# A change to a kernel

A Trainium2 kernel in Tile. Each change is traced through the code before it is run; then its result is given, and at the end why.

## The inputs

From the reference program:

~~~python
D_MODEL = 1024
BATCH = 1
SEQ = 1024
DEPTH = 2
DEC_BATCH = 1
DEC_SEQ = 64
PAST_LEN = 512
CHUNK = 64
N_MIXERS = 2
N_ATTN_LAYERS = (DEPTH + 1) // 2
N_SSM_LAYERS = DEPTH // 2
N_HEADS = 16
N_KV_HEADS = 4
HEAD_DIM = D_MODEL // N_HEADS
Q_PER_KV = N_HEADS // N_KV_HEADS
QKV_DIM = (N_HEADS + 2 * N_KV_HEADS) * HEAD_DIM
ROT_DIM = HEAD_DIM // 4
ROPE_THETA = 500000.0
WINDOW = 128
BAND_CHUNKS = WINDOW // CHUNK
GROUP_SIZE = 16
N_GROUPS = D_MODEL // GROUP_SIZE
STATE_DIM = 64
D_FF = 2816
CONV_WIDTH = 3
NORM_EPS = 1e-6
NEG_INF = -1e30
kernel_name = 'swa_sink_s5_convffn_stream_step'
_drawn_inputs = setup_inputs
def setup_inputs(seed: int = 0) -> dict:
    key = jax.random.key(seed)
    ks = iter(jax.random.split(key, 40))
    f32 = jnp.float32
    def nrm(shape, scale=1.0):
        return jax.random.normal(next(ks), shape, f32) * scale
    na, ns = N_ATTN_LAYERS, N_SSM_LAYERS
    win_rows = min(WINDOW, PAST_LEN)
    lam_im = jnp.pi * jnp.arange(STATE_DIM, dtype=f32)[None, None, :] + nrm((ns, N_GROUPS, STATE_DIM), 0.01)
    return {
        'x_prompt': nrm((BATCH, SEQ, D_MODEL)),
        'x_sample': nrm((DEC_BATCH, DEC_SEQ, D_MODEL)),
        'cache_k': nrm((na, DEC_BATCH, win_rows, N_KV_HEADS, HEAD_DIM)),
        'cache_v': nrm((na, DEC_BATCH, win_rows, N_KV_HEADS, HEAD_DIM)),
        'state_ssm_re': nrm((ns, DEC_BATCH, N_GROUPS, STATE_DIM), 0.5),
        'state_ssm_im': nrm((ns, DEC_BATCH, N_GROUPS, STATE_DIM), 0.5),
        'cache_conv': nrm((DEPTH, DEC_BATCH, CONV_WIDTH - 1, 2 * D_FF)),
        'g_pre_mix': 1.0 + nrm((DEPTH, D_MODEL), 0.05),
        'g_post_mix': 1.0 + nrm((DEPTH, D_MODEL), 0.05),
        'g_pre_ffn': 1.0 + nrm((DEPTH, D_MODEL), 0.05),
        'g_post_ffn': 1.0 + nrm((DEPTH, D_MODEL), 0.05),
        'w_qkv': nrm((na, D_MODEL, QKV_DIM), D_MODEL ** -0.5),
        'b_qkv': nrm((na, QKV_DIM), 0.02),
        'attn_sinks': nrm((na, N_HEADS), 0.5),
        'w_o': nrm((na, D_MODEL, D_MODEL), D_MODEL ** -0.5),
        'b_o': nrm((na, D_MODEL), 0.02),
        'ssm_lam_re': -0.5 + nrm((ns, N_GROUPS, STATE_DIM), 0.01),
        'ssm_lam_im': lam_im,
        'ssm_log_dt': jax.random.uniform(next(ks), (ns, N_GROUPS), f32, math.log(1e-3), math.log(1e-1)),
        'ssm_b_re': nrm((ns, N_GROUPS, STATE_DIM, GROUP_SIZE), (2 * GROUP_SIZE) ** -0.5),
        'ssm_b_im': nrm((ns, N_GROUPS, STATE_DIM, GROUP_SIZE), (2 * GROUP_SIZE) ** -0.5),
        'ssm_c_re': nrm((ns, N_GROUPS, GROUP_SIZE, STATE_DIM), (2 * STATE_DIM) ** -0.5),
        'ssm_c_im': nrm((ns, N_GROUPS, GROUP_SIZE, STATE_DIM), (2 * STATE_DIM) ** -0.5),
        'ssm_d': nrm((ns, D_MODEL)),
        'w_glu': nrm((ns, D_MODEL, 2 * D_MODEL), D_MODEL ** -0.5),
        'b_glu': nrm((ns, 2 * D_MODEL), 0.02),
        'w_up': nrm((DEPTH, D_MODEL, 2 * D_FF), D_MODEL ** -0.5),
        'conv_w': nrm((DEPTH, CONV_WIDTH, 2 * D_FF), CONV_WIDTH ** -0.5),
        'conv_b': nrm((DEPTH, 2 * D_FF), 0.02),
        'w_down': nrm((DEPTH, D_FF, D_MODEL), D_FF ** -0.5),
    }
def setup_inputs(seed=0):
    import zlib
    import numpy as np
    out = dict(_drawn_inputs(seed))
    spreads = {}
    factors = {'attn_sinks': 8.0, 'ssm_lam_re': 15.91, 'b_glu': 3.101}
    for name, (base, spread) in spreads.items():
        noise = np.random.default_rng([zlib.crc32(name.encode()), seed]).standard_normal(out[name].shape)
        drawn = base * np.exp(spread * noise) if base else spread * noise
        out[name] = jnp.asarray(drawn.astype(out[name].dtype))
    for name, factor in factors.items():
        out[name] = (out[name] * factor).astype(out[name].dtype)
    return out
~~~

## The kernel

This version passes the check below. Parts that the changes do not touch are left out, as marked.

~~~python
import os
import math
from contextlib import ExitStack
import concourse.bass as bass
import concourse.tile as tile
from concourse import mybir
from concourse._compat import with_exitstack
F32 = mybir.dt.float32
F32R = mybir.dt.float32r
I32 = mybir.dt.int32
AF = mybir.ActivationFunctionType
ALU = mybir.AluOpType
AX = mybir.AxisListType
P = 128
D = 1024
KD = 8
SEQ, DEC, PAST = 1024, 64, 512
T = SEQ + DEC
BLK = [(0, 384), (384, 384), (768, 320)]
DFF = 2816
KF = DFF // P
MAGIC = 0x5F3759DF
AHEAD = 2
NC_ = 137
OBC, OCC, OTB = 128, 320, 576
PRM = 852
class Core:
    def __init__(self, ctx, tc, a):
        self.ctx, self.tc, self.nc, self.a = ctx, tc, tc.nc, a
        nc = self.nc
        pool = lambda n, **k: ctx.enter_context(tc.tile_pool(name=n, bufs=1, **k))
# ... lines 32 to 42 left out
        self.wts = pool("wts")
        self.blk = pool("blk")
        self.yp = pool("yp")
        self.tmp = pool("tmp")
        self.small = pool("small")
        self.ps = pool("ps", space=bass.MemoryType.PSUM)
        self.dram = pool("dr", space=bass.MemoryType.DRAM)
        jp = self.col_minus_row()
        self.ident = self.const.tile([P, P], F32, name="ident")
        nc.vector.tensor_scalar(self.ident, jp, 0.0, None, op0=ALU.is_equal)
        self.ones = self.const.tile([P, 1], F32, name="ones")
        nc.vector.memset(self.ones, 1.0 / D)
        pp = a["pp"]
        self.pp = self.const.tile([P, pp.shape[1]], F32, name="ppt")
        nc.gpsimd.dma_start(self.pp, pp)
        self.nsnk = self.const.tile([P, 8], F32, name="nsnk")
        nc.vector.tensor_scalar(self.nsnk, self.pp[:, PPO["snk"]:PPO["snk"] + 8], -1.0, None, op0=ALU.mult)
    def col_minus_row(self):
        jp = self.t4([P, P], "jp", I32)
        self.nc.gpsimd.iota(jp, pattern=[[1, P]], base=0, channel_multiplier=-1)
        return jp
    def bt(self, pool, b, name, dt=F32):
        n = BLK[b][1]
        if b < 2:
            return pool.tile([P, KD, n], dt, name=name, tag=pool.name + "A", bufs=4 if pool is self.blk else 2)
        return pool.tile([P, KD, n], dt, name=name, tag=pool.name + "B", bufs=2 if pool is self.blk else 1)
    def t4(self, shape, name, dt=F32):
        return self.tmp.tile(shape, dt, name=name, tag="t4", bufs=4)
    def big(self, shape, name, dt=F32R):
        return self.wts.tile(shape, dt, name=name, tag="big", bufs=6)
    def pt(self, shape, name):
        return self.prep.tile(shape, F32, name=name, tag="pt", bufs=4)
    def mm_ps(self, name="mm"):
        return self.ps.tile([P, 512], F32, name=name, tag="mm", bufs=6)
    def sm_ps(self, name="sm"):
        return self.ps.tile([P, 512], F32, name=name, tag="sm", bufs=2)
    @staticmethod
    def staged(units, lag=1):
        live = []
        for u in units + [None] * 8:
            if u is not None:
                live.append(u)
            for v in list(reversed(live)):
                if next(v, StopIteration) is StopIteration:
                    live.remove(v)
    @staticmethod
    def tail_order(n, k):
        return [(m, b) for m in range(n - k) for b in range(3)] + [(m, b) for b in range(3) for m in range(n - k, n)]
    def unit(self, src):
        while len(self.wsrc) and len(self.ready) < 1 + AHEAD:
            x = self.wsrc.pop(0)
            self.ready.append((x, self.load_unit(x)))
        x, w = self.ready.pop(0)
        assert x is src or x == src, "order of use"
        return w
    def load_unit(self, src):
        nc = self.nc
        raw = self.wts.tile([P, D], F32, name="raw", bufs=2)
        ap = self.a[src[0]]
        for i in src[1:]:
            ap = ap[i]
        nc.sync.dma_start(raw, ap)
        w = self.big([P, 2, D], "whl")
        nc.scalar.activation(w[:, 0], raw, AF.Copy)
        nc.vector.tensor_sub(w[:, 1], raw, w[:, 0].bitcast(F32))
        return w
    def mm3(self, out, w, sl, xh, xl, start, stop):
        nc = self.nc
        nc.tensor.matmul(out, w[:, 0, sl], xl, start=start, stop=False)
        nc.tensor.matmul(out, w[:, 0, sl], xh, start=False, stop=False)
        nc.tensor.matmul(out, w[:, 1, sl], xh, start=False, stop=stop)
    def rstd(self, src, n):
        nc = self.nc
        sq = []
        for q in range(4):
            sq.append(self.t4([P, 2, n], "sq"))
            nc.scalar.activation(sq[q], src[:, 2 * q:2 * q + 2], AF.Square)
            if q % 2:
                (nc.gpsimd if q == 1 else nc.vector).tensor_add(sq[q - 1], sq[q - 1], sq[q])
        acc = sq[0]
        nc.vector.tensor_add(acc, acc, sq[2])
        nt = (n + P - 1) // P
        st = self.sm_ps("st")
        for i in range(nt):
            w = min(P, n - i * P)
            for h in range(2):
                nc.tensor.matmul(st[:w, i:i + 1], acc[:, h, i * P:i * P + w], self.ones, start=h == 0, stop=h == 1)
        v = self.small.tile([P, 4, 3], F32, name="nv", bufs=3)
        if n % P:
            nc.vector.memset(v, 1.0)
        hx, r, t = v[:, 1, :nt], v[:, 2, :nt], v[:, 3, :nt]
        for s, e, w in ((0, n // P, P), (n // P, nt, n % P)):
            if e > s:
                nc.vector.tensor_scalar(v[:w, 0, s:e], st[:w, s:e], 1e-6, None, op0=ALU.add)
        x = v[:, 0, :nt]
        nc.vector.tensor_scalar(hx, x, -0.5, None, op0=ALU.mult)
        ri = r.bitcast(I32)
        nc.vector.tensor_scalar(ri, x.bitcast(I32), 1, None, op0=ALU.logical_shift_right)
        nc.vector.tensor_scalar(ri, ri, -1.0, float(MAGIC), op0=ALU.mult, op1=ALU.add)
        for _ in range(3):
            nc.vector.tensor_mul(t, r, r)
            nc.vector.tensor_mul(t, t, hx)
            nc.vector.scalar_tensor_tensor(r, t, 1.5, r, op0=ALU.add, op1=ALU.mult)
        pr = self.sm_ps("pr")
        for i in range(nt):
            w = min(P, n - i * P)
            nc.tensor.transpose(pr[:, i * P:i * P + w], r[:w, i:i + 1].to_broadcast([w, P]), self.ident[:w, :w])
        return pr
    def pre_norm(self, xt, b, g, split=True):
        nc = self.nc
        n = BLK[b][1]
        pr = self.rstd(xt, n)
        if not split:
            h = self.bt(self.blk, b, "h")
            for k in range(KD):
                nc.vector.scalar_tensor_tensor(h[:, k], xt[:, k], g[:, k:k + 1], pr[:, :n], op0=ALU.mult, op1=ALU.mult)
            return h
        hh, hl = self.bt(self.blk, b, "hh", F32R), self.bt(self.blk, b, "hl", F32R)
        for q in range(4):
            t = self.t4([P, 2, n], "nt")
            for k in range(2):
                nc.vector.scalar_tensor_tensor(t[:, k], xt[:, 2 * q + k], g[:, 2 * q + k:2 * q + k + 1], pr[:, :n],
                                               op0=ALU.mult, op1=ALU.mult)
            nc.scalar.activation(hh[:, 2 * q:2 * q + 2], t, AF.Copy)
            nc.vector.tensor_sub(hl[:, 2 * q:2 * q + 2], t, hh[:, 2 * q:2 * q + 2].bitcast(F32))
        return hh, hl
    def post_norm(self, y, b, g, xsrc):
        nc = self.nc
        n = BLK[b][1]
        pr = self.rstd(y, n)
        for q in range(4):
            xl = self.t4([P, 2, n], "xl")
            nc.gpsimd.dma_start(xl, xsrc[:, 2 * q:2 * q + 2])
            for k in range(2 * q, 2 * q + 2):
                nc.vector.scalar_tensor_tensor(y[:, k], y[:, k], g[:, k:k + 1], pr[:, :n], op0=ALU.mult, op1=ALU.mult)
            (nc.gpsimd if q < 2 else nc.vector).tensor_add(y[:, 2 * q:2 * q + 2], y[:, 2 * q:2 * q + 2], xl)
    def ffn(self, i, h, after, side=None):
        nc, tc, a = self.nc, self.tc, self.a
        off = PPO
        cw = lambda j, m: self.pp[:, off["cw"] + (i * 3 + j) * 44 + m:off["cw"] + (i * 3 + j) * 44 + m + 1]
        cb = lambda m: self.pp[:, off["cb"] + i * 44 + m:off["cb"] + i * 44 + m + 1]
        y = [None] * 3
        cst = self.small.tile([P, 44, 2, 2], F32, name="cst", bufs=1)
        def up_tile(m):
            w = self.unit(("w_up", i, m))
            u = self.t4([P, T + 4], "u")
            nc.vector.memset(u[:, 0:2], 0.0)
            c0 = off["cc"] + (i * 44 + m) * 2
            nc.vector.tensor_copy(u[:, SEQ + 2:SEQ + 4], self.pp[:, c0:c0 + 2])
            for b, (t0, n) in enumerate(BLK):
                ps = self.mm_ps()
                for k in range(KD):
                    self.mm3(ps[:, :n], w, slice(k * P, (k + 1) * P), h[b][0][:, k], h[b][1][:, k], k == 0, k == KD - 1)
                np_ = min(n, SEQ - t0)
                nc.scalar.activation(u[:, t0 + 2:t0 + 2 + np_], ps[:, :np_], AF.Copy)
                if np_ < n:
                    nc.scalar.activation(u[:, SEQ + 4:], ps[:, np_:n], AF.Copy)
            nc.vector.tensor_copy(cst[:, m], bass.AP(tensor=u.tensor, offset=u[:, SEQ:SEQ + 2].offset,
                                                     ap=[u.ap[0], [T + 2 - SEQ, 2], [1, 2]]))
            t = self.t4([P, T + 2], "t")
            nc.vector.tensor_scalar(t, u[:, 0:T + 2], cw(0, m), cb(m), op0=ALU.mult, op1=ALU.add)
            nc.vector.scalar_tensor_tensor(t, u[:, 1:T + 3], cw(1, m), t, op0=ALU.mult, op1=ALU.add)
            nc.vector.scalar_tensor_tensor(t, u[:, 2:T + 4], cw(2, m), t, op0=ALU.mult, op1=ALU.add)
            return t
        def g_tile(f):
            ta = up_tile(f)
            nc.scalar.activation(ta, ta, AF.Gelu_apprx_tanh)
            tb = up_tile(KF + f)
            nc.vector.tensor_mul(ta[:, :SEQ], ta[:, :SEQ], tb[:, :SEQ])
            nc.vector.tensor_mul(ta[:, SEQ + 2:], ta[:, SEQ + 2:], tb[:, SEQ + 2:])
            gp = self.big([P, 2, T], "g")
            for s, d, n in ((0, 0, SEQ), (SEQ + 2, SEQ, DEC)):
                nc.scalar.activation(gp[:, 0, d:d + n], ta[:, s:s + n], AF.Copy)
                nc.vector.tensor_sub(gp[:, 1, d:d + n], ta[:, s:s + n], gp[:, 0, d:d + n].bitcast(F32))
            return gp
        def down(c, gs, last):
            ws = [self.unit(("w_down", i, 2 * c + k)) for k in range(2)]
            def part(b):
                t0, n = BLK[b]
                if c == 0:
                    y[b] = self.bt(self.yp, b, "y")
                for m in range(KD):
                    ps = self.mm_ps()
                    for k in range(2):
                        self.mm3(ps[:, :n], ws[k], slice(m * P, (m + 1) * P), gs[k][:, 0, t0:t0 + n], gs[k][:, 1, t0:t0 + n],
                                 k == 0, k == 1)
                    if c == 0:
                        nc.scalar.activation(y[b][:, m], ps[:, :n], AF.Copy)
                    else:
                        nc.vector.tensor_add(y[b][:, m], y[b][:, m], ps[:, :n])
                if last:
                    after(b, y[b])
            for b in range(3):
                part(b)
        prev = None
        for c in range(KF // 2):
            gs = []
            for k in range(2):
                gs.append(g_tile(2 * c + k))
                for _ in range(2):
                    if side is not None:
                        next(side, None)
            if prev is not None:
                down(c - 1, prev, False)
            prev = gs
        nc.gpsimd.dma_start(a["o_conv"][i], cst.rearrange("p m s j -> p (m s j)"))
        down(KF // 2 - 1, prev, True)
    def attention(self, h, after):
        nc, tc, a = self.nc, self.tc, self.a
        off = PPO
        with tc.tile_pool(name="at", bufs=1) as ap:
            kT = ap.tile([P, 2, T + P], F32, name="kT")
            vt = ap.tile([P, 10, 2 * P], F32, name="vt")
            cs = [self.t4([P, T], f"cs{i}") for i in range(2)]
            bv = ap.tile([P, 2 * P], F32, name="bv")
            for i in range(2):
                nc.gpsimd.dma_start(cs[i], a["rope"][:, i])
            nc.gpsimd.dma_start(bv, a["b_v"].to_broadcast([P, 2 * P]))
            nc.gpsimd.dma_start(kT[:, :, T:], a["cache_k"])
            nc.gpsimd.dma_start(vt[:, 9], a["cache_v"])
            swap = [i + 8 if i < 8 else i - 8 if i < 16 else i for i in range(32)]
            q = [None] * 3
            def rope_tile(m, dst):
                w = self.unit(("w_qk", m))
                for b, (t0, n) in enumerate(BLK):
                    ps = self.mm_ps()
                    for k in range(KD):
                        self.mm3(ps[:, :n], w, slice(k * P, (k + 1) * P), h[b][0][:, k], h[b][1][:, k], k == 0, k == KD - 1)
                    x = self.t4([P, 2, n], "rx")
                    bc = off["bqkv"] + m
                    nc.scalar.activation(x[:, 0], ps[:, :n], AF.Identity, bias=self.pp[:, bc:bc + 1])
                    nc.vector.stream_shuffle(x[:, 1], x[:, 0], swap)
                    nc.gpsimd.tensor_mul(x[:, 1], x[:, 1], cs[1][:, t0:t0 + n])
                    nc.vector.tensor_mul(x[:, 0], x[:, 0], cs[0][:, t0:t0 + n])
                    nc.vector.tensor_add(dst(b), x[:, 0], x[:, 1])
            for p in range(2):
                rope_tile(8 + p, lambda b: kT[:, p, BLK[b][0]:BLK[b][0] + BLK[b][1]])
            wv = [self.unit(("w_v", i)) for i in range(2)]
            for tt in range(9):
                b = min(tt // 3, 2)
                o = tt * P - BLK[b][0] if tt < 8 else BLK[2][1] - P
                ps = self.mm_ps()
                for k in range(KD):
                    w, s = wv[k // 4], slice((k % 4) * 256, (k % 4) * 256 + 256)
                    hh, hl = h[b][0][:, k, o:o + P], h[b][1][:, k, o:o + P]
                    nc.tensor.matmul(ps[:, :256], hl, w[:, 0, s], start=k == 0, stop=False)
                    nc.tensor.matmul(ps[:, :256], hh, w[:, 0, s], start=False, stop=False)
                    nc.tensor.matmul(ps[:, :256], hh, w[:, 1, s], start=False, stop=k == KD - 1)
                nc.vector.tensor_add(vt[:, tt], bv, ps[:, :256])
            for p in range(2):
                nc.gpsimd.dma_start(a["o_kp"][:, p], kT[:, p, SEQ - P:SEQ])
                nc.gpsimd.dma_start(a["o_ks"][:, p, :64], kT[:, p, T + 64:])
                nc.gpsimd.dma_start(a["o_ks"][:, p, 64:], kT[:, p, SEQ:T])
            nc.gpsimd.dma_start(a["o_vp"], vt[:, 7])
            nc.gpsimd.dma_start(a["o_vs"][:64], vt[64:, 9])
            nc.gpsimd.dma_start(a["o_vs"][64:], vt[64:, 8])
            for b in range(3):
                q[b] = self.bt(self.yp, b, "q")
# ... lines 301 to 303 left out
            def scores(c, p):
# ... lines 305 to 331 left out
                s4 = self.small.tile([P, 5, 4], F32, name="s4", bufs=3)
# ... lines 333 to 369 left out
                if oh[b] is None:
                    oh[b] = self.bt(self.blk, b, "oh", F32R), self.bt(self.blk, b, "ol", F32R)
                oo = [x[:, p * 4:p * 4 + 4, t0:t0 + 64] for x in oh[b]]
                pr = po[:, :256].rearrange("d (j q) -> d j q", j=4)
                nc.scalar.activation(oo[0], pr, AF.Copy)
                nc.vector.tensor_sub(oo[1], pr, oo[0].bitcast(F32))
            self.staged([scores(c, p) for c in range(17) for p in range(2)])
        y = [None] * 3
        ws = {}
        for m, b in self.tail_order(KD, 5):
            t0, n = BLK[b]
            if True:
                if m not in ws:
                    ws[m] = self.unit(("w_o", m))
                w = ws[m]
                if m == 0:
                    y[b] = self.bt(self.yp, b, "y")
                ps = self.mm_ps()
                for k in range(KD):
                    self.mm3(ps[:, :n], w, slice(k * P, (k + 1) * P), oh[b][0][:, k], oh[b][1][:, k], k == 0, k == KD - 1)
                nc.scalar.activation(y[b][:, m], ps[:, :n], AF.Identity, bias=self.pp[:, off["bo"] + m:off["bo"] + m + 1])
                if m == KD - 1:
                    after(b, y[b])
    def ssm_setup(self):
        nc, a = self.nc, self.a
        NG = 64
        self.prm = self.dram.tile([P, NG, PRM], F32, name="prm")
        self.kd = self.dram.tile([NG * 32, 15, 16], F32, name="kd")
        self.sd = self.dram.tile([P, NG, 2, 16], F32, name="sd")
        self.cf = self.const.tile([P, 5, NG], F32, name="cf")
        self.sg = self.const.tile([P, 2], F32, name="sg")
        nc.vector.memset(self.sg[:64, 0:1], -1.0)
        nc.vector.memset(self.sg[64:, 0:1], 1.0)
        nc.vector.memset(self.sg[:64, 1:2], 1.0)
        nc.vector.memset(self.sg[64:, 1:2], -1.0)
    def ssm_small(self):
        nc, a = self.nc, self.a
        V = nc.vector
        NG = 64
        ta, tb = self.pt([P, 17, NG], "sa"), self.pt([P, 17, NG], "sb")
        pw = [self.pt([P, NG, 16], f"pw{i}") for i in range(2)]
        nc.gpsimd.dma_start(ta[:, 0:3], a["s_lam"])
        lr, li = ta[:, 0], ta[:, 1]
        T1, T2, T3, T4_ = (tb[:, 13 + i] for i in range(4))
        ts = lambda o, i, s1, o1, s2=None, o2=None: V.tensor_scalar(o, i, s1, s2, op0=o1, **({"op1": o2} if o2 is not None else {}))
        MUL, ADD, SUB = ALU.mult, ALU.add, ALU.subtract
        def exp(out, x):
            big = 12582912.0 + 127.0
            ts(T1, x, 1.4426950408889634, MUL, big, ADD)
            ts(T2, T1, big, SUB)
            V.scalar_tensor_tensor(T3, T2, -0.693145751953125, x, op0=MUL, op1=ADD)
            V.scalar_tensor_tensor(T3, T2, -1.42860677e-6, T3, op0=MUL, op1=ADD)
            V.tensor_scalar(T1.bitcast(I32), T1.bitcast(I32), 23, None, op0=ALU.logical_shift_left)
            ts(T2, T3, 1.0 / 40320, MUL)
            for k in range(7, 0, -1):
                V.scalar_tensor_tensor(T2, T2, 1.0 / math.factorial(k), T3, op0=ADD, op1=MUL)
            V.scalar_tensor_tensor(out, T2, 1.0, T1, op0=ADD, op1=MUL)
        dt, mag, ang, sn, cs = (ta[:, 3 + i] for i in range(5))
# ... lines 428 to 450 left out
        pr, pi = pw
# ... lines 452 to 495 left out
    def ssm_chunk(self, q):
        nc, a = self.nc, self.a
        G = nc.vector
# ... lines 499 to 505 left out
        bc = self.prep.tile([P, 4, 160], F32, name="bc")
        pw = self.prep.tile([P, 4, 2, 16], F32, name="pw")
        nc.gpsimd.dma_start(pw, self.sd[:, gs])
        nc.gpsimd.dma_start(bc[:, :, 0:80], a["s_bc"][:, gs])
        bs, bw, ca, cb = (bc[:, :, 16 * i:16 * i + 16] for i in range(4))
        bb, b2, nb, na = bc[:, :, 80:112], bc[:, :, 112:128], bc[:, :, 128:144], bc[:, :, 144:160]
        t1 = self.pt([P, 2, 4, P], "t1")
        tmp = t1[:, 0]
# ... lines 514 to 526 left out
        pp = self.pt([P, 4, 2, P], "pp")
# ... lines 528 to 538 left out
        kt = self.prep.tile([P, P + 16], F32, name="kt")
# ... lines 540 to 579 left out
    def ssm_toeplitz(self, q):
        nc = self.nc
        tl, tp = self.pt([P, 8, P], "tl"), self.pt([P, 8, P], "tp")
        kd = self.kd
        for s in range(8):
            src = bass.AP(tensor=kd.tensor, offset=kd[8 * q * 32:8 * q * 32 + 1, 7 - s].offset, ap=[[240, 16], [7680, 8], [1, P]])
            dst = tl.rearrange("(j s) g f -> j s g f", s=8)[:, s]
            nc.gpsimd.dma_start(dst, src)
        nc.scalar.activation(tp.rearrange("p g (i t) -> p g i t", i=16), tl.rearrange("p g (t i) -> p g i t", i=16), AF.Copy)
        nc.gpsimd.dma_start(self.prm[:, 8 * q:8 * q + 8, 0:P], tp)
    def ssm_prep(self):
        self.prep_ctx = self.tc.tile_pool(name="prep", bufs=1)
        self.prep = self.prep_ctx.__enter__()
        self.ssm_small()
        yield
        for q in range(16):
            self.ssm_chunk(q)
            yield
            if q % 2 == 1:
                self.ssm_toeplitz(q // 2)
                yield
    def ssm_norm(self, xt, b, g):
        nc = self.nc
        t0, n = BLK[b]
        if b == 0:
            self.hd = self.dram.tile([D, 8, NC_], F32, name="hd")
        c0 = t0 // 8
        segs = [(0, n, 0)] if b < 2 else [(0, 256, 0), (256, 320, 33)]
        nb = 48 if b < 2 else 41
        pr = self.rstd(xt, n)
        for q in range(4):
            t = self.t4([P, 2, 8, nb], "nt")
            for k in range(2):
                kk = 2 * q + k
                for u, v, c in segs:
                    nc.vector.scalar_tensor_tensor(t[:, k, :, c:c + (v - u) // 8].rearrange("p s c -> p c s"),
                                                   xt[:, kk, u:v].rearrange("p (c s) -> p c s", s=8), g[:, kk:kk + 1],
                                                   pr[:, u:v].rearrange("p (c s) -> p c s", s=8), op0=ALU.mult, op1=ALU.mult)
                if b == 2:
                    nc.gpsimd.memset(t[:, k, :, 32:33], 0.0)
                nc.gpsimd.dma_start(self.hd[kk * P:kk * P + P, :, c0:c0 + nb], t[:, k])
    def ssm(self, after):
        nc, tc, a = self.nc, self.tc, self.a
        off = PPO
        self.prep_ctx.__exit__(None, None, None)
        U = []
        yd = self.dram.tile([D, 8, NC_], F32, name="yd")
        zh, zl = [None] * 3, [None] * 3
        with tc.tile_pool(name="ss", bufs=1) as sp:
            for i, ng in enumerate((22, 22, 18, 2)):
                if i < 3:
                    u = self.yp.tile([P, ng, NC_], F32, name="U", tag="ypA" if i < 2 else "ypB", bufs=2 if i < 2 else 1)
                else:
                    u = sp.tile([P, ng, NC_], F32, name="U3")
                o = sum((22, 22, 18, 2)[:i])
                nc.gpsimd.dma_start(u, self.hd[o * 16:(o + ng) * 16].rearrange("(g j) s c -> (j s) g c", j=16))
                U += [u[:, g] for g in range(ng)]
            h0 = sp.tile([P, 64], F32, name="h0")
            nc.gpsimd.dma_start(h0, a["s_h0"])
            fin = sp.tile([P, 2, 64, 2], F32, name="fin")
            ys = [None]
            def batch(q):
                pm = self.big([P, 2, PRM], "pm", F32)
                nc.sync.dma_start(pm, self.prm[:, 2 * q:2 * q + 2])
                cos, sin = pm[:, :, OTB:OTB + 138], pm[:, :, OTB + 138:OTB + 276]
                p1, p2 = ([self.mm_ps("p1"), self.mm_ps("p2")])
                v2 = lambda x: x[:, 0:2 * NC_].rearrange("p (g c) -> p g c", g=2)
                for e in range(2):
                    nc.tensor.matmul(v2(p1)[:, e], pm[:, e, OBC:OBC + P], U[2 * q + e], start=True, stop=True)
                    nc.tensor.matmul(v2(p2)[:, e], pm[:, e, OBC + 64:OBC + 192], U[2 * q + e], start=True, stop=True)
                wk = sp.tile([P, 2, 274], F32, name="wk", bufs=3)
# ... lines 651 to 655 left out
                gt = sp.tile([P, 3, 2, 138], F32, name="gt", bufs=3)
# ... lines 657 to 698 left out
            ps = self.sm_ps("fps")
            nc.tensor.matmul(ps[:, :P], perm, fin[:, 1].rearrange("p g s -> p (g s)"), start=True, stop=True)
            fo = sp.tile([P, P], F32, name="fo")
            nc.vector.tensor_add(fo, fin[:, 0].rearrange("p g s -> p (g s)"), ps[:, :P])
            nc.gpsimd.dma_start(a["o_st"], fo)
        y = [None] * 3
        ws = {}
        for m, b in self.tail_order(KD, 2):
            t0, n = BLK[b]
            if True:
                if m not in ws:
                    ws[m] = self.unit(("w_glu", m)), self.unit(("w_glu", m + KD))
                wa, wb = ws[m]
                if m == 0:
                    y[b] = self.bt(self.yp, b, "y")
                pa, pb = self.mm_ps("pa"), self.mm_ps("pb")
                for ps, w in ((pb, wb), (pa, wa)):
                    for k in range(KD):
                        self.mm3(ps[:, :n], w, slice(k * P, (k + 1) * P), zh[b][:, k], zl[b][:, k], k == 0, k == KD - 1)
                sg = self.t4([P, n], "sg")
                bg = off["bglu"] + m
                nc.scalar.activation(sg, pb[:, :n], AF.Sigmoid, bias=self.pp[:, bg + 8:bg + 9])
                nc.vector.scalar_tensor_tensor(y[b][:, m], pa[:, :n], self.pp[:, bg:bg + 1], sg, op0=ALU.add, op1=ALU.mult)
                if m == KD - 1:
                    after(b, y[b])
PPO = {}
def pp_layout():
    o = 0
    for n, w in (("g", 64), ("snk", 8), ("bqkv", 10), ("bo", 8), ("ssmd", 8), ("bglu", 16), ("cw", 2 * 3 * 44), ("cb", 88), ("cc", 176)):
        PPO[n] = o
        o += w
    return o
PPW = pp_layout()
# ... lines 732 to 748 left out
    unit = lambda w: np.ascontiguousarray(w.reshape(KD, P, -1, P).transpose(2, 1, 0, 3)).reshape(-1, P, D)
# ... lines 750 to 759 left out
    rope = np.zeros((2, 64, 2, T), np.float32)
# ... lines 761 to 769 left out
    st = lambda u, v: np.concatenate([u, v], 0)
# ... lines 771 to 776 left out
OUTS = {"o_y": (P, KD, T), "o_conv": (2, P, 176), "o_kp": (P, 2, P), "o_ks": (P, 2, P), "o_vp": (P, 256), "o_vs": (P, 256), "o_st": (P, P)}
def build(tc, a):
    nc = tc.nc
    with ExitStack() as ctx:
        c = Core(ctx, tc, a)
        g = lambda j: c.pp[:, PPO["g"] + j * 8:PPO["g"] + j * 8 + 8]
        cols = lambda v: [v[:, :, t0:t0 + n] for t0, n in BLK]
        xin = cols(a["x"])
        xd = [c.dram.tile([P, KD, T], F32, name=f"x{i}") for i in range(3)]
        h = []
        for b in range(3):
            xt = c.bt(c.yp, b, "y")
            nc.gpsimd.dma_start(xt, xin[b])
            h.append(c.pre_norm(xt, b, g(0)))
        c.ssm_setup()
        def then(post, xs, xo, pre):
            nxt = [None] * 3
            def f(b, y):
                c.post_norm(y, b, g(post), xs[b])
                nc.gpsimd.dma_start(xo[b], y)
                if pre == 4:
                    c.ssm_norm(y, b, g(pre))
                elif pre is not None:
                    nxt[b] = c.pre_norm(y, b, g(pre))
            return f, nxt
        f, n1 = then(1, xin, cols(xd[0]), 2)
        c.attention(h, f)
        side = c.ssm_prep()
        f, _ = then(3, cols(xd[0]), cols(xd[1]), 4)
        c.ffn(0, n1, f, side)
        for _ in side:
            pass
        f, n2 = then(5, cols(xd[1]), cols(xd[2]), 6)
        c.ssm(f)
        f, _ = then(7, cols(xd[2]), cols(a["o_y"]), None)
        c.ffn(1, n2, f)
def kernel(**inputs):
    import numpy as np
    import concourse.bacc as _bacc
    from concourse.bass_utils import run_bass_kernel_spmd as _run
    arr = host_inputs(inputs)
    nc = _bacc.Bacc("TRN2", target_bir_lowering=False, num_devices=1)
    a = {k: nc.dram_tensor("in_" + k, v.shape, F32, kind="ExternalInput").ap() for k, v in arr.items()}
    for k, s in OUTS.items():
        a[k] = nc.dram_tensor("out_" + k, s, F32, kind="ExternalOutput").ap()
    with tile.TileContext(nc) as tc:
        build(tc, a)
    r = _run(nc, [{"in_" + k: v for k, v in arr.items()}], core_ids=[0]).results[0]
    y = np.ascontiguousarray(r["out_o_y"].transpose(1, 0, 2).reshape(D, T).T)
    kk = lambda n: np.ascontiguousarray(r[n].transpose(2, 1, 0)).reshape(1, 1, P, 4, 64)
    vv = lambda n: r[n].reshape(1, 1, P, 4, 64)
    st = lambda h, j: np.ascontiguousarray(r["out_o_st"].reshape(2, 64, 64, 2)[h, :, :, j].T)[None, None]
    cv = r["out_o_conv"].reshape(2, P, 44, 2, 2).transpose(3, 0, 4, 2, 1).reshape(2, 2, 1, 2, 5632)
    return (y[None, :SEQ], y[None, SEQ:], kk("out_o_kp"), vv("out_o_vp"), kk("out_o_ks"), vv("out_o_vs"),
            st(0, 0), st(1, 0), st(0, 1), st(1, 1), cv[0], cv[1])
~~~

## The check

Each version is built for the chip and then run in the instruction-level simulator with its race detector on. The run must end, and the outputs must be finite and agree with the reference within bounds. A version can fail by a data race, a semaphore race, a deadlock, NaN or inf, wrong values, a read of memory that it has not written, or a refusal by the build. The simulator fills memory that was never written with NaN and refuses most reads of bytes that still belong to an earlier tile. Tile gives a tile its slot at its first write; tiles of one tag take their slots in the order in which the code first writes them, while other ready work may be reordered; a deadlock over slots is found when the kernel is built. The race detector takes semaphore waits and drains, with what follows from them, as order. Queue order serves between TensorE's matmuls and transposes, except in the row-tile case below; on another engine it does not order a compute instruction's write after an earlier compute instruction's read, whatever the distance. It also counts as data races, when nothing orders them, two engines on one PSUM bank and 32-partition quadrant, reads included; two matmuls from different row tiles of one tiling mode into one bank and quadrant; and two Pool instructions in which different Q7 cores both read or both write the same 16 partitions, the cores being counted from each operand's start partition. A wait on an engine's compute instruction covers its earlier compute instructions. Most reads of SBUF or PSUM bytes last written under another tensor's name are refused, padding included.

## Change 1, to the kernel above

~~~diff
--- before.py
+++ after.py
@@ -1,6 +1,6 @@
 import os
 import math
-from contextlib import ExitStack
+from contextlib import ExitStack, contextmanager
 import concourse.bass as bass
 import concourse.tile as tile
 from concourse import mybir
@@ -67,11 +67,17 @@
             return pool.tile([P, KD, n], dt, name=name, tag=pool.name + "A", bufs=4 if pool is self.blk else 2)
         return pool.tile([P, KD, n], dt, name=name, tag=pool.name + "B", bufs=2 if pool is self.blk else 1)
     def t4(self, shape, name, dt=F32):
-        return self.tmp.tile(shape, dt, name=name, tag="t4", bufs=4)
+        return self.tmp.tile(shape, dt, name=name, tag="t4", bufs=5)
     def big(self, shape, name, dt=F32R):
         return self.wts.tile(shape, dt, name=name, tag="big", bufs=6)
+    @contextmanager
+    def boundary(self):
+        with self.tc.tile_pool(name="bd", bufs=1) as self.bd:
+            yield
+    def n2(self, n, name):
+        return self.bd.tile([P, 2, n], F32, name=name, tag="n2", bufs=6)
     def pt(self, shape, name):
-        return self.prep.tile(shape, F32, name=name, tag="pt", bufs=4)
+        return self.prep.tile(shape, F32, name=name, tag="pt", bufs=3)
     def mm_ps(self, name="mm"):
         return self.ps.tile([P, 512], F32, name=name, tag="mm", bufs=6)
     def sm_ps(self, name="sm"):
@@ -111,72 +117,68 @@
         nc.tensor.matmul(out, w[:, 0, sl], xl, start=start, stop=False)
         nc.tensor.matmul(out, w[:, 0, sl], xh, start=False, stop=False)
         nc.tensor.matmul(out, w[:, 1, sl], xh, start=False, stop=stop)
-    def rstd(self, src, n):
+    def rstd(self, src, n, extra=False):
         nc = self.nc
         sq = []
         for q in range(4):
-            sq.append(self.t4([P, 2, n], "sq"))
+            sq.append(self.n2(n, "sq"))
             nc.scalar.activation(sq[q], src[:, 2 * q:2 * q + 2], AF.Square)
             if q % 2:
                 (nc.gpsimd if q == 1 else nc.vector).tensor_add(sq[q - 1], sq[q - 1], sq[q])
         acc = sq[0]
         nc.vector.tensor_add(acc, acc, sq[2])
-        nt = (n + P - 1) // P
+        cuts = [(c, min(c + P, n)) for c in range(0, n, P)] + ([(n - P, n)] if extra else [])
         st = self.sm_ps("st")
-        for i in range(nt):
-            w = min(P, n - i * P)
+        for i, (c, e) in enumerate(cuts):
             for h in range(2):
-                nc.tensor.matmul(st[:w, i:i + 1], acc[:, h, i * P:i * P + w], self.ones, start=h == 0, stop=h == 1)
-        v = self.small.tile([P, 4, 3], F32, name="nv", bufs=3)
+                nc.tensor.matmul(st[:e - c, i:i + 1], acc[:, h, c:e], self.ones, start=h == 0, stop=h == 1)
+        nt = len(cuts)
+        v = self.small.tile([P, 4, 4], F32, name="nv", bufs=4)
+        x, hx, r, t = (v[:, i, :nt] for i in range(4))
         if n % P:
             nc.vector.memset(v, 1.0)
-        hx, r, t = v[:, 1, :nt], v[:, 2, :nt], v[:, 3, :nt]
-        for s, e, w in ((0, n // P, P), (n // P, nt, n % P)):
-            if e > s:
-                nc.vector.tensor_scalar(v[:w, 0, s:e], st[:w, s:e], 1e-6, None, op0=ALU.add)
-        x = v[:, 0, :nt]
-        nc.vector.tensor_scalar(hx, x, -0.5, None, op0=ALU.mult)
+            k = n // P
+            nc.vector.tensor_scalar(x[:, :k], st[:, :k], 1e-6, None, op0=ALU.add)
+            nc.vector.tensor_scalar(x[:n % P, k:k + 1], st[:n % P, k:k + 1], 1e-6, None, op0=ALU.add)
+            if extra:
+                nc.vector.tensor_scalar(x[:, k + 1:], st[:, k + 1:nt], 1e-6, None, op0=ALU.add)
+        else:
+            nc.vector.tensor_scalar(x, st[:, :nt], 1e-6, None, op0=ALU.add)
         ri = r.bitcast(I32)
         nc.vector.tensor_scalar(ri, x.bitcast(I32), 1, None, op0=ALU.logical_shift_right)
+        nc.vector.tensor_scalar(hx, x, -0.5, None, op0=ALU.mult)
         nc.vector.tensor_scalar(ri, ri, -1.0, float(MAGIC), op0=ALU.mult, op1=ALU.add)
         for _ in range(3):
             nc.vector.tensor_mul(t, r, r)
             nc.vector.tensor_mul(t, t, hx)
             nc.vector.scalar_tensor_tensor(r, t, 1.5, r, op0=ALU.add, op1=ALU.mult)
         pr = self.sm_ps("pr")
-        for i in range(nt):
-            w = min(P, n - i * P)
-            nc.tensor.transpose(pr[:, i * P:i * P + w], r[:w, i:i + 1].to_broadcast([w, P]), self.ident[:w, :w])
-        return pr
-    def pre_norm(self, xt, b, g, split=True):
+        for i, (c, e) in enumerate(cuts[:(n + P - 1) // P]):
+            w = e - c
+            nc.tensor.transpose(pr[:, c:e], r[:w, i:i + 1].to_broadcast([w, P]), self.ident[:w, :w])
+        return pr, r
+    def pre_norm(self, xt, b, g, rb, extra=False):
         nc = self.nc
-        n = BLK[b][1]
-        pr = self.rstd(xt, n)
-        if not split:
-            h = self.bt(self.blk, b, "h")
-            for k in range(KD):
-                nc.vector.scalar_tensor_tensor(h[:, k], xt[:, k], g[:, k:k + 1], pr[:, :n], op0=ALU.mult, op1=ALU.mult)
-            return h
+        t0, n = BLK[b]
         hh, hl = self.bt(self.blk, b, "hh", F32R), self.bt(self.blk, b, "hl", F32R)
-        for q in range(4):
-            t = self.t4([P, 2, n], "nt")
-            for k in range(2):
-                nc.vector.scalar_tensor_tensor(t[:, k], xt[:, 2 * q + k], g[:, 2 * q + k:2 * q + k + 1], pr[:, :n],
-                                               op0=ALU.mult, op1=ALU.mult)
-            nc.scalar.activation(hh[:, 2 * q:2 * q + 2], t, AF.Copy)
-            nc.vector.tensor_sub(hl[:, 2 * q:2 * q + 2], t, hh[:, 2 * q:2 * q + 2].bitcast(F32))
-        return hh, hl
+        for k in range(KD):
+            gk = g[:, k:k + 1]
+            nc.scalar.activation(hh[:, k], xt[:, k], AF.Copy, scale=gk)
+            nc.vector.scalar_tensor_tensor(hl[:, k], xt[:, k], gk, hh[:, k].bitcast(F32), op0=ALU.mult, op1=ALU.subtract)
+        pr, r = self.rstd(xt, n, extra)
+        nc.scalar.activation(rb[:, t0:t0 + n], pr[:, :n], AF.Copy)
+        return hh, hl, r
     def post_norm(self, y, b, g, xsrc):
         nc = self.nc
         n = BLK[b][1]
-        pr = self.rstd(y, n)
+        pr, _ = self.rstd(y, n)
         for q in range(4):
-            xl = self.t4([P, 2, n], "xl")
+            xl = self.n2(n, "xl")
             nc.gpsimd.dma_start(xl, xsrc[:, 2 * q:2 * q + 2])
             for k in range(2 * q, 2 * q + 2):
                 nc.vector.scalar_tensor_tensor(y[:, k], y[:, k], g[:, k:k + 1], pr[:, :n], op0=ALU.mult, op1=ALU.mult)
-            (nc.gpsimd if q < 2 else nc.vector).tensor_add(y[:, 2 * q:2 * q + 2], y[:, 2 * q:2 * q + 2], xl)
-    def ffn(self, i, h, after, side=None):
+            (nc.gpsimd if q % 2 else nc.vector).tensor_add(y[:, 2 * q:2 * q + 2], y[:, 2 * q:2 * q + 2], xl)
+    def ffn(self, i, h, rb, after, side=None):
         nc, tc, a = self.nc, self.tc, self.a
         off = PPO
         cw = lambda j, m: self.pp[:, off["cw"] + (i * 3 + j) * 44 + m:off["cw"] + (i * 3 + j) * 44 + m + 1]
@@ -194,13 +196,13 @@
                 for k in range(KD):
                     self.mm3(ps[:, :n], w, slice(k * P, (k + 1) * P), h[b][0][:, k], h[b][1][:, k], k == 0, k == KD - 1)
                 np_ = min(n, SEQ - t0)
-                nc.scalar.activation(u[:, t0 + 2:t0 + 2 + np_], ps[:, :np_], AF.Copy)
+                nc.vector.tensor_mul(u[:, t0 + 2:t0 + 2 + np_], rb[:, t0:t0 + np_], ps[:, :np_])
                 if np_ < n:
-                    nc.scalar.activation(u[:, SEQ + 4:], ps[:, np_:n], AF.Copy)
+                    nc.vector.tensor_mul(u[:, SEQ + 4:], rb[:, SEQ:], ps[:, np_:n])
             nc.vector.tensor_copy(cst[:, m], bass.AP(tensor=u.tensor, offset=u[:, SEQ:SEQ + 2].offset,
                                                      ap=[u.ap[0], [T + 2 - SEQ, 2], [1, 2]]))
             t = self.t4([P, T + 2], "t")
-            nc.vector.tensor_scalar(t, u[:, 0:T + 2], cw(0, m), cb(m), op0=ALU.mult, op1=ALU.add)
+            nc.scalar.activation(t, u[:, 0:T + 2], AF.Identity, bias=cb(m), scale=cw(0, m))
             nc.vector.scalar_tensor_tensor(t, u[:, 1:T + 3], cw(1, m), t, op0=ALU.mult, op1=ALU.add)
             nc.vector.scalar_tensor_tensor(t, u[:, 2:T + 4], cw(2, m), t, op0=ALU.mult, op1=ALU.add)
             return t
@@ -237,26 +239,30 @@
         prev = None
         for c in range(KF // 2):
             gs = []
+            f_ = 2 * c
             for k in range(2):
                 gs.append(g_tile(2 * c + k))
-                for _ in range(2):
+                for _ in range(1 if f_ + k < 3 else 2):
                     if side is not None:
                         next(side, None)
             if prev is not None:
                 down(c - 1, prev, False)
             prev = gs
         nc.gpsimd.dma_start(a["o_conv"][i], cst.rearrange("p m s j -> p (m s j)"))
-        down(KF // 2 - 1, prev, True)
-    def attention(self, h, after):
+        if side is not None:
+            for _ in side:
+                pass
+        with self.boundary():
+            down(KF // 2 - 1, prev, True)
+    def attention(self, h, rb, after):
         nc, tc, a = self.nc, self.tc, self.a
         off = PPO
         with tc.tile_pool(name="at", bufs=1) as ap:
             kT = ap.tile([P, 2, T + P], F32, name="kT")
             vt = ap.tile([P, 10, 2 * P], F32, name="vt")
-            cs = [self.t4([P, T], f"cs{i}") for i in range(2)]
-            bv = ap.tile([P, 2 * P], F32, name="bv")
-            for i in range(2):
-                nc.gpsimd.dma_start(cs[i], a["rope"][:, i])
+            cs = self.big([P, 2, T], "cs", F32)
+            bv = self.t4([P, 2 * P], "bv")
+            nc.gpsimd.dma_start(cs, a["rope"])
             nc.gpsimd.dma_start(bv, a["b_v"].to_broadcast([P, 2 * P]))
             nc.gpsimd.dma_start(kT[:, :, T:], a["cache_k"])
             nc.gpsimd.dma_start(vt[:, 9], a["cache_v"])
@@ -270,10 +276,11 @@
                         self.mm3(ps[:, :n], w, slice(k * P, (k + 1) * P), h[b][0][:, k], h[b][1][:, k], k == 0, k == KD - 1)
                     x = self.t4([P, 2, n], "rx")
                     bc = off["bqkv"] + m
-                    nc.scalar.activation(x[:, 0], ps[:, :n], AF.Identity, bias=self.pp[:, bc:bc + 1])
+                    nc.vector.tensor_mul(x[:, 0], rb[:, t0:t0 + n], ps[:, :n])
+                    nc.scalar.activation(x[:, 0], x[:, 0], AF.Identity, bias=self.pp[:, bc:bc + 1])
                     nc.vector.stream_shuffle(x[:, 1], x[:, 0], swap)
-                    nc.gpsimd.tensor_mul(x[:, 1], x[:, 1], cs[1][:, t0:t0 + n])
-                    nc.vector.tensor_mul(x[:, 0], x[:, 0], cs[0][:, t0:t0 + n])
+                    nc.gpsimd.tensor_mul(x[:, 1], x[:, 1], cs[:, 1, t0:t0 + n])
+                    nc.vector.tensor_mul(x[:, 0], x[:, 0], cs[:, 0, t0:t0 + n])
                     nc.vector.tensor_add(dst(b), x[:, 0], x[:, 1])
             for p in range(2):
                 rope_tile(8 + p, lambda b: kT[:, p, BLK[b][0]:BLK[b][0] + BLK[b][1]])
@@ -288,7 +295,8 @@
                     nc.tensor.matmul(ps[:, :256], hl, w[:, 0, s], start=k == 0, stop=False)
                     nc.tensor.matmul(ps[:, :256], hh, w[:, 0, s], start=False, stop=False)
                     nc.tensor.matmul(ps[:, :256], hh, w[:, 1, s], start=False, stop=k == KD - 1)
-                nc.vector.tensor_add(vt[:, tt], bv, ps[:, :256])
+                i = tt - 3 * b if tt < 8 else 3
+                nc.vector.scalar_tensor_tensor(vt[:, tt], ps[:, :256], h[b][2][:, i:i + 1], bv, op0=ALU.mult, op1=ALU.add)
             for p in range(2):
                 nc.gpsimd.dma_start(a["o_kp"][:, p], kT[:, p, SEQ - P:SEQ])
                 nc.gpsimd.dma_start(a["o_ks"][:, p, :64], kT[:, p, T + 64:])
@@ -376,20 +384,21 @@
             self.staged([scores(c, p) for c in range(17) for p in range(2)])
         y = [None] * 3
         ws = {}
-        for m, b in self.tail_order(KD, 5):
-            t0, n = BLK[b]
-            if True:
-                if m not in ws:
-                    ws[m] = self.unit(("w_o", m))
-                w = ws[m]
-                if m == 0:
-                    y[b] = self.bt(self.yp, b, "y")
-                ps = self.mm_ps()
-                for k in range(KD):
-                    self.mm3(ps[:, :n], w, slice(k * P, (k + 1) * P), oh[b][0][:, k], oh[b][1][:, k], k == 0, k == KD - 1)
-                nc.scalar.activation(y[b][:, m], ps[:, :n], AF.Identity, bias=self.pp[:, off["bo"] + m:off["bo"] + m + 1])
-                if m == KD - 1:
-                    after(b, y[b])
+        with self.boundary():
+            for m, b in self.tail_order(KD, 5):
+                t0, n = BLK[b]
+                if True:
+                    if m not in ws:
+                        ws[m] = self.unit(("w_o", m))
+                    w = ws[m]
+                    if m == 0:
+                        y[b] = self.bt(self.yp, b, "y")
+                    ps = self.mm_ps()
+                    for k in range(KD):
+                        self.mm3(ps[:, :n], w, slice(k * P, (k + 1) * P), oh[b][0][:, k], oh[b][1][:, k], k == 0, k == KD - 1)
+                    nc.scalar.activation(y[b][:, m], ps[:, :n], AF.Identity, bias=self.pp[:, off["bo"] + m:off["bo"] + m + 1])
+                    if m == KD - 1:
+                        after(b, y[b])
     def ssm_setup(self):
         nc, a = self.nc, self.a
         NG = 64
@@ -597,7 +606,9 @@
             yield
             if q % 2 == 1:
                 self.ssm_toeplitz(q // 2)
-                yield
+                if q < 15:
+                    yield
+        self.prep_ctx.__exit__(None, None, None)
     def ssm_norm(self, xt, b, g):
         nc = self.nc
         t0, n = BLK[b]
@@ -606,7 +617,7 @@
         c0 = t0 // 8
         segs = [(0, n, 0)] if b < 2 else [(0, 256, 0), (256, 320, 33)]
         nb = 48 if b < 2 else 41
-        pr = self.rstd(xt, n)
+        pr, _ = self.rstd(xt, n)
         for q in range(4):
             t = self.t4([P, 2, 8, nb], "nt")
             for k in range(2):
@@ -621,8 +632,7 @@
     def ssm(self, after):
         nc, tc, a = self.nc, self.tc, self.a
         off = PPO
-        self.prep_ctx.__exit__(None, None, None)
-        U = []
+        U, late = [], []
         yd = self.dram.tile([D, 8, NC_], F32, name="yd")
         zh, zl = [None] * 3, [None] * 3
         with tc.tile_pool(name="ss", bufs=1) as sp:
@@ -632,14 +642,18 @@
                 else:
                     u = sp.tile([P, ng, NC_], F32, name="U3")
                 o = sum((22, 22, 18, 2)[:i])
-                nc.gpsimd.dma_start(u, self.hd[o * 16:(o + ng) * 16].rearrange("(g j) s c -> (j s) g c", j=16))
+                hv = self.hd[o * 16:(o + ng) * 16].rearrange("(g j) s c -> (j s) g c", j=16)
+                nc.gpsimd.dma_start(u[:, :, :96], hv[:, :, :96])
+                late.append((u, hv))
                 U += [u[:, g] for g in range(ng)]
+            for u, hv in late:
+                nc.gpsimd.dma_start(u[:, :, 96:], hv[:, :, 96:])
             h0 = sp.tile([P, 64], F32, name="h0")
             nc.gpsimd.dma_start(h0, a["s_h0"])
             fin = sp.tile([P, 2, 64, 2], F32, name="fin")
             ys = [None]
             def batch(q):
-                pm = self.big([P, 2, PRM], "pm", F32)
+                pm = self.big([P, 2, PRM], "pm", F32) if q >= 6 else self.blk.tile([P, 2, PRM], F32, name="pm", tag="blkA" if q % 3 < 2 else "blkB", bufs=4 if q % 3 < 2 else 2)
                 nc.sync.dma_start(pm, self.prm[:, 2 * q:2 * q + 2])
                 cos, sin = pm[:, :, OTB:OTB + 138], pm[:, :, OTB + 138:OTB + 276]
                 p1, p2 = ([self.mm_ps("p1"), self.mm_ps("p2")])
@@ -703,24 +717,25 @@
             nc.gpsimd.dma_start(a["o_st"], fo)
         y = [None] * 3
         ws = {}
-        for m, b in self.tail_order(KD, 2):
-            t0, n = BLK[b]
-            if True:
-                if m not in ws:
-                    ws[m] = self.unit(("w_glu", m)), self.unit(("w_glu", m + KD))
-                wa, wb = ws[m]
-                if m == 0:
-                    y[b] = self.bt(self.yp, b, "y")
-                pa, pb = self.mm_ps("pa"), self.mm_ps("pb")
-                for ps, w in ((pb, wb), (pa, wa)):
-                    for k in range(KD):
-                        self.mm3(ps[:, :n], w, slice(k * P, (k + 1) * P), zh[b][:, k], zl[b][:, k], k == 0, k == KD - 1)
-                sg = self.t4([P, n], "sg")
-                bg = off["bglu"] + m
-                nc.scalar.activation(sg, pb[:, :n], AF.Sigmoid, bias=self.pp[:, bg + 8:bg + 9])
-                nc.vector.scalar_tensor_tensor(y[b][:, m], pa[:, :n], self.pp[:, bg:bg + 1], sg, op0=ALU.add, op1=ALU.mult)
-                if m == KD - 1:
-                    after(b, y[b])
+        with self.boundary():
+            for m, b in self.tail_order(KD, 2):
+                t0, n = BLK[b]
+                if True:
+                    if m not in ws:
+                        ws[m] = self.unit(("w_glu", m)), self.unit(("w_glu", m + KD))
+                    wa, wb = ws[m]
+                    if m == 0:
+                        y[b] = self.bt(self.yp, b, "y")
+                    pa, pb = self.mm_ps("pa"), self.mm_ps("pb")
+                    for ps, w in ((pb, wb), (pa, wa)):
+                        for k in range(KD):
+                            self.mm3(ps[:, :n], w, slice(k * P, (k + 1) * P), zh[b][:, k], zl[b][:, k], k == 0, k == KD - 1)
+                    sg = self.t4([P, n], "sg")
+                    bg = off["bglu"] + m
+                    nc.scalar.activation(sg, pb[:, :n], AF.Sigmoid, bias=self.pp[:, bg + 8:bg + 9])
+                    nc.vector.scalar_tensor_tensor(y[b][:, m], pa[:, :n], self.pp[:, bg:bg + 1], sg, op0=ALU.add, op1=ALU.mult)
+                    if m == KD - 1:
+                        after(b, y[b])
 PPO = {}
 def pp_layout():
     o = 0
@@ -784,32 +799,35 @@
         xin = cols(a["x"])
         xd = [c.dram.tile([P, KD, T], F32, name=f"x{i}") for i in range(3)]
         h = []
-        for b in range(3):
-            xt = c.bt(c.yp, b, "y")
-            nc.gpsimd.dma_start(xt, xin[b])
-            h.append(c.pre_norm(xt, b, g(0)))
+        rb = c.t4([P, T], "rb")
+        with c.boundary():
+            for b in range(3):
+                xt = c.bt(c.yp, b, "y")
+                for q in range(4):
+                    nc.gpsimd.dma_start(xt[:, 2 * q:2 * q + 2], xin[b][:, 2 * q:2 * q + 2])
+                h.append(c.pre_norm(xt, b, g(0), rb, b == 2))
         c.ssm_setup()
         def then(post, xs, xo, pre):
             nxt = [None] * 3
+            rb = []
             def f(b, y):
                 c.post_norm(y, b, g(post), xs[b])
                 nc.gpsimd.dma_start(xo[b], y)
                 if pre == 4:
                     c.ssm_norm(y, b, g(pre))
                 elif pre is not None:
-                    nxt[b] = c.pre_norm(y, b, g(pre))
-            return f, nxt
-        f, n1 = then(1, xin, cols(xd[0]), 2)
-        c.attention(h, f)
-        side = c.ssm_prep()
-        f, _ = then(3, cols(xd[0]), cols(xd[1]), 4)
-        c.ffn(0, n1, f, side)
-        for _ in side:
-            pass
-        f, n2 = then(5, cols(xd[1]), cols(xd[2]), 6)
+                    if b == 0:
+                        rb.append(c.t4([P, T], "rb"))
+                    nxt[b] = c.pre_norm(y, b, g(pre), rb[0])
+            return f, nxt, rb
+        f, n1, r1 = then(1, xin, cols(xd[0]), 2)
+        c.attention(h, rb, f)
+        f, _, _ = then(3, cols(xd[0]), cols(xd[1]), 4)
+        c.ffn(0, n1, r1[0], f, c.ssm_prep())
+        f, n2, r2 = then(5, cols(xd[1]), cols(xd[2]), 6)
         c.ssm(f)
-        f, _ = then(7, cols(xd[2]), cols(a["o_y"]), None)
-        c.ffn(1, n2, f)
+        f, _, _ = then(7, cols(xd[2]), cols(a["o_y"]), None)
+        c.ffn(1, n2, r2[0], f)
 def kernel(**inputs):
     import numpy as np
     import concourse.bacc as _bacc
~~~

### Trace

**Step 1. The hunks, in order.**
- Import: `contextmanager` is added.
- `t4` goes from 4 to 5 slots. `boundary` opens pool `bd`, and `n2` gives tag `n2` six slots of [P, 2, n]. `pt` goes from 4 to 3 slots.
- `rstd`: squares move to `n2`, `cuts` replaces the width arithmetic, an optional fourth column appears, `nv` becomes [P, 4, 4] with 4 slots, and `r` is returned too.
- `pre_norm`: `hh`/`hl` now hold x·g without the norm. The norm factor goes to `rb`, a [P, T] tile on `t4`.
- `post_norm`: `xl` moves to `n2`, and the GpSimd adds are chosen by `q % 2`.
- `ffn`: PSUM is multiplied by `rb` on evacuation, the first tap moves to ScalarE, `side` is paced differently and drained, and the last `down` runs inside `boundary`.
- `attention`: `cs` moves to `big`, `bv` to `t4`, q/k are scaled by `rb`, v by `r`, and the output projection runs inside `boundary`.
- `ssm_prep` closes its own pool. `ssm` loads U in two column ranges, and `pm` for q < 6 comes from `blk`.
- `build`: passes `rb` along and loads x in quarters.

**Step 2. `rstd` with n = 384 and n = 320.** For n = 384 the cuts are (0,128), (128,256), (256,384), and `x` is filled from `st[:, :3]`, all rows written by 128-wide matmuls. For n = 320 with `extra`, the cuts are (0,128), (128,256), (256,320), (192,320). Is any unwritten PSUM row read? Columns 0 and 1 are full, `st[:n % P, k:k + 1]` reads only 64 rows of column 2, and `st[:, k+1:nt]` is column 3, whose cut is 128 wide. Rows 64 to 127 of `x` column 2 hold 1.0 from `nc.vector.memset(v, 1.0)`. Without `extra`, nt = 3 and column 3 is never touched. `hx` now comes after the first shift, but both read `x` and both precede the Newton loop. The transposes take `cuts[:3]`, and the last one uses 64 rows. This closes clean.

**Step 3. The algebra of the deferred norm.** Does every consumer of `h` apply the factor? `up_tile` multiplies by `rb[:, t0:t0 + np_]` and, for block 2 (np_ = 256), by `rb[:, SEQ:]`, which is 64 columns against `ps[:, 256:320]`. `rope_tile` multiplies first and adds the bias afterwards. For v, token tile tt = 0 takes column 0 of block 0, tt = 7 takes block 2 column 1 (o = 128), and tt = 8 takes o = 320 − 128 = 192 with i = 3, exactly the extra cut. `bv` is added after scaling. `cst` is copied from the already scaled `u`. The values agree with normalising first.

**Step 4. Operand legality.** `tensor_mul(u, rb, ps)` and the v `scalar_tensor_tensor` each have one PSUM tensor input; the Trainium skill's PSUM page allows VectorE at most one. `hl` is formed from `xt`, a pointer scalar and `hh.bitcast(F32)`, all starting at partition 0. ScalarE takes `scale=gk` and `scale=cw, bias=cb` as [P, 1] operands, which the Trainium skill's ScalarE page provides for. GpSimd touches only `y` and `xl` in SBUF.

**Step 5. Lifetime of `rb` and `r`.** `rb` is first written by `nc.scalar.activation(rb[:, t0:t0 + n], ...)`, block by block, so all 1088 columns are written before the consumers run. In attention, `rb` and `bv` hold two of five `t4` slots, leaving three for `rx`. In `ffn`, `rb` plus `u`, `ta`, `u`, `tb` makes five, and the first `u` is finished before the third need arises. In `ssm`, `rb` leaves four slots for `sg`. For `nv`, three tiles live until the v loop, out of four slots, and no further norm is traced before that loop. The new `then` creates its `rb` at b == 0, and `r1[0]` is read only after `attention` returns. Slots suffice on the printed lines.

**Step 6. `n2` and PSUM slots.** One `rstd` writes four squares: `sq[1]` and `sq[3]` end at the pair adds, and `sq[2]` ends at the accumulate. `sq[0]` ends at the ones-matmuls. Four `xl` tiles follow, each ending at its add. Six slots never need two norms held at once. `post_norm` keeps `pr` only through its own four quarters, then `pre_norm` takes `st` and `pr`; tag `sm` has two slots, and each frees without a later tile being needed.

**Step 7. `big` with `cs`.** `cs` is first written before the first weight. At the second `w_v` call, the live tiles are `cs`, two `w_v` and two prefetched `w_qk`: five of six. The shape [P, 2, T] equals `a["rope"]`, whose columns the old code sliced as `[:, i]`. Closed by `bufs=6`.

**Step 8. Side generator and pool nesting.** Is `prep` closed before `bd` opens? Yields: 1 + 16 + 7 = 24. Calls: one for each of the first three tiles, then two, 3 + 38 = 41 in total. The 25th call reaches `self.prep_ctx.__exit__`, so the explicit drain finds nothing left. No pool is opened between, so the nesting stays last-in, first-out. The `at` and `ss` pools are likewise closed before their `boundary`.

**Step 9. U and `pm`.** Blocks 0 and 1 fill `hd` columns 0 to 95, and block 2 starts at c0 = 96 with nb = 41, ending at 137. The two loads together cover all of `u`, and each matmul waits on both. For q = 0..5 the `blk` tags are A, A, B, A, A, B: four of four and two of two. 6816 bytes fit slots of 12288 and 10240. The earlier holders were the `ffn` inputs, read last by `up_tile`.

**Step 10. `pt` with three slots.** `ssm_small` names four `pt` tiles: `ta`, `tb` and two `pw`. Does the fourth first write wait for something that itself needs it? `pw[1]` needs one of the first three tiles released before its first write. The lines that would decide when `tb` or `ta` is last used are left out (428 to 450 and 452 to 495), so the risk stays open. In `ssm_chunk` the printed `t1` and `pp` make two, and the toeplitz `tl`, `tp` make two. No printed line shows a cycle.

**Step 11. Space.** Printed tiles: `wts` 8192 + 52224, `blk` 69632, `yp` 34816, `tmp` 5 × 4368 = 21840. `const` is about 4404 and `small` about 1200, giving 192308. With `at` (9728 + 10240) the sum is 212276 against about 208 KiB. With `prep` (3 × 4352 + 3648 = 16704) it is 209012, with `bd` 18432 it is 210740, and with the printed `ss` tiles (about 19400) 211708. It fits on printed tiles, but with only a few hundred bytes over in attention; left-out allocations cannot be added.

**Step 12. Forecast.** No printed line leads to a failure. The open risks are the fourth `pt` tile (deadlock at build) and the narrow space in `at`. The riskiest new access is the v scaling at tt = 8, closed by the cut `(n - P, n)` in column 3. A pass is the forecast, with a deadlock next.

Verdict before the run: it passes the check (chance of passing: 62 in 100).

### Result

The version deadlocked.

~~~text
DeadlockException: Deadlock detected!
Tile bc_5008 (needed by I-5013, InstMemset from kernel.py::524) is waiting for a slot of tag 'bc' (without tag= or offset=, a tile's tag is its name) of pool 'prep' (bufs=1); all of that tag's slots are held by bc_4702.
Tile pw1_4291 (needed by I-4351, InstMemset from kernel.py::462) is waiting for a slot of tag 'pt' of pool 'prep' (bufs=3); all of that tag's slots are held by pw0_4290, sa_4288, sb_4289.
Tile raw_14362 (needed by I-14363, InstDMACopy from kernel.py::110) is waiting for a slot of tag 'raw' (without tag= or offset=, a tile's tag is its name) of pool 'wts' (bufs=2); all of that tag's slots are held by raw_14190, raw_14195.
If the tiles on a line above must be live at the same time, raise bufs= for their tag or give some of them another tag.
  line 840, in kernel: with tile.TileContext(nc) as tc:
~~~

## Trying a fix

Step 10 left this fault open: pw1_4291 finds all three 'pt' slots held by sa_4288, sb_4289 and pw0_4290, since `pt` went from four to three. The bc and raw lines likely follow. A fourth slot adds at least 4352 bytes, beyond step 11's room; `t4` slots hold pw1's 4096 bytes.

~~~diff
--- before.py
+++ after.py
@@ -417,5 +417,5 @@
         NG = 64
         ta, tb = self.pt([P, 17, NG], "sa"), self.pt([P, 17, NG], "sb")
-        pw = [self.pt([P, NG, 16], f"pw{i}") for i in range(2)]
+        pw = [self.pt([P, NG, 16], "pw0"), self.t4([P, NG, 16], "pw1")]
         nc.gpsimd.dma_start(ta[:, 0:3], a["s_lam"])
         lr, li = ta[:, 0], ta[:, 1]
~~~

`sa`, `sb` and `pw0` now fill the three `pt` slots, while `pw1` takes one of five `t4` slots. Beside `rb`, a `g_tile` needs at most three more, so five suffice, and `ssm_small` waits for no later tile. No space is added. The risks are a left-out fourth live `pt` tile in `ssm_chunk`, and the narrow space of step 11, which the deadlock may have hidden. A pass is more likely. Chance of passing: 72 in 100.

The patched version passed the check.

The pass confirms that one `pt` slot was missing, that the other waits followed, and that the space suffices; the patched version was not run on a chip. The patch cures the fault and keeps the change. It gives up one `t4` slot while `ssm_small` runs, some freedom to overlap the next `g_tile`. `pw0`, of the same size, would likely have served too. That `ssm_small` waits for no later tile was a guess at left-out lines.

## Why change 1 failed

The deciding rule is Tile's: a tile gets its slot at its first write, and a slot that nothing can release in time is a deadlock found when the kernel is built. `bufs=4` on tag `pt` protected these lines before the change, one slot for each of the four tiles made at the top of `ssm_small`. The uses that keep the first three live are likely in the left-out lines.

On a chip. The build stops while the instructions are being ordered, so no program exists and nothing reaches a chip.

The trace in hindsight. Step 10 reached the right place and then let it go: "No printed line shows a cycle." It left open whether one of the first three tiles would be released in time. The printed code spoke against a release. `pr, pi = pw` is a real and imaginary pair, so `pw0` is likely still wanted when `pw1` begins. `ta` holds `dt, mag, ang, sn, cs`. `tb` has 17 rows, of which only the last four, `tb[:, 13 + i]`, are named, as scratch, and `exp` works in three of them. Four handles made together, under a count lowered to three, should have weighed above a pass.

Step 12 then put the pass first with this risk open. Step 8 recounts correctly (24 yields, 41 calls), but does not bear on the slots. Step 11's space held: the patched version adds none and passed. Step 4 is false where it says that GpSimd touches only `y` and `xl`: it also adds `sq` tiles in `rstd` and multiplies `x[:, 1]` by `cs` in `rope_tile`. Those tiles are in SBUF too, so the step's conclusion stands. The run of the patched version showed no second fault.

To carry over. When a change lowers `bufs` for a tag, count in each function the tiles of that tag made together, and treat a count above the new number as a likely slot deadlock unless a line shows one is last used before the extra tile's first write.
